# A change to a kernel

A Trainium2 kernel in raw Bass. Each change is traced through the code before it is run; then its result is given, and at the end why.

## The inputs

From the reference program:

~~~python
D_MODEL = 1024
BATCH = 1
SEQ = 256
DEPTH = 4
N_MIXERS = 3
EPS = 1e-6
D_FF = -(-8 * D_MODEL // (3 * 256)) * 256
FOURIER_GROUP = 128
N_FOURIER_GROUPS = D_MODEL // FOURIER_GROUP
S5_GROUP = 16
S5_GROUPS = D_MODEL // S5_GROUP
S5_STATE = 64
S5_DT_MIN = 1e-3
S5_DT_MAX = 1e-1
HEAD_DIM = 64
HEADS_PER_GROUP = D_MODEL // HEAD_DIM
DILATED_GROUPS = ((128, 1), (512, 4), (2048, 16))
N_ATTN_GROUPS = len(DILATED_GROUPS)
N_ATTN_HEADS = N_ATTN_GROUPS * HEADS_PER_GROUP
QKV_WIDTH = N_ATTN_GROUPS * 3 * HEADS_PER_GROUP * HEAD_DIM
ATTN_OUT = HEADS_PER_GROUP * HEAD_DIM
NUM_BUCKETS = 32
MAX_DISTANCE = 1024
N_LAYERS_A = (DEPTH + 2) // 3
N_LAYERS_B = (DEPTH + 1) // 3
N_LAYERS_C = DEPTH // 3
DEPTH_2 = 2
SSD_HEADS = 16
SSD_HEAD_DIM = 64
D_SSD = SSD_HEADS * SSD_HEAD_DIM
SSD_GROUPS = 2
SSD_STATE = 128
SSD_CONV = 4
SSD_CHUNK = 256
CONV_DIM = D_SSD + 2 * SSD_GROUPS * SSD_STATE
ATT_HEADS = 8
ATT_HEAD_DIM = 128
D_ATT = ATT_HEADS * ATT_HEAD_DIM
IDX_HEADS = 8
def setup_inputs(seed=0):
    out = dict(first_inputs(seed))
    for name, value in second_inputs(seed + 1).items():
        if name != "x":
            out[name + "_2"] = value
    return out
def setup_inputs(seed=0):
    import zlib
    import numpy as np
    out = dict(_drawn_inputs(seed))
    spreads = {}
    factors = {'s5_lambda_re': 34.821,
     'attn_q_gain': 4.033,
     'attn_k_gain': 4.183,
     'norm_ffn1_2': 5.644,
     'norm_mix_2': 2.824,
     'conv_b_2': 11.276,
     'ssd_norm_2': 19.682,
     'norm_ffn2_2': 7.997,
     'final_norm_2': 8.055,
     'd_skip_2': 8.0}
    for name, (base, spread) in spreads.items():
        noise = np.random.default_rng([zlib.crc32(name.encode()), seed]).standard_normal(out[name].shape)
        drawn = base * np.exp(spread * noise) if base else spread * noise
        out[name] = jnp.asarray(drawn.astype(out[name].dtype))
    for name, factor in factors.items():
        out[name] = (out[name] * factor).astype(out[name].dtype)
    return out
~~~

## The kernel

This version passes the check below. Parts that the changes do not touch are left out, as marked.

~~~python
import itertools
from contextlib import ExitStack
import numpy as np
import concourse.bass as bass
from concourse import mybir
from concourse.alu_op_type import AluOpType as ALU
F32 = mybir.dt.float32
F32R = mybir.dt.float32r
ACT = mybir.ActivationFunctionType
AX = mybir.AxisListType
P = 128
D = 1024
S = 256
KT = D // P
# ... lines 15 to 18 left out
SLOTS = 3
# ... lines 20 to 32 left out
BUCKETS = 32
# ... lines 34 to 46 left out
ROPE_I = E // 4
TAKEN = -3e38
LOG_TERMS = 8
S5_T = 8
S5_C = S // S5_T
S5_P = 16
# ... lines 53 to 69 left out
    for kind, i in todo:
        st = {"kind": kind, "i": i, "n0": panel, "xr": xr}
        if kind in ("norm", "final"):
# ... lines 73 to 96 left out
def build(nc, A, out, stop=None):
# ... lines 98 to 100 left out
    for n, (st, after) in enumerate(zip(stages, stages[1:] + [{}])):
# ... lines 102 to 104 left out
    with ExitStack() as ctx:
        def sb(name, shape, dt=F32):
            return ctx.enter_context(nc.sbuf_tensor(name, shape, dt))
        def sem(name):
            return ctx.enter_context(nc.semaphore(name))
        raw = sb("raw", [P, SLOTS, PANEL])
# ... lines 111 to 127 left out
        ident = sb("ident", [P, P])
# ... lines 129 to 131 left out
        bank = [psum[:, i, :] for i in range(8)]
        panel_loaded = [sem(f"panel_loaded{i}") for i in range(SLOTS)]
        hi_ready = sem("hi_ready")
        lo_ready = sem("lo_ready")
# ... lines 136 to 167 left out
        s5_fill = sem("s5_fill")
        s5_evac = sem("s5_evac")
# ... lines 170 to 178 left out
        s5_pair_ready = sem("s5_pair_ready")
        s5_z_part = sem("s5_z_part")
        s5_z_ready = sem("s5_z_ready")
        s5_w_part = sem("s5_w_part")
        s5_w_ready = sem("s5_w_ready")
# ... lines 184 to 189 stand in the diff
        s5_y_ready = sem("s5_y_ready")
        s5_hd_ready = sem("s5_hd_ready")
        s5_skip_ready = sem("s5_skip_ready")
# ... lines 193 to 286 left out
        DFT_E = S // 2 + 1
# ... lines 288 to 291 left out
        NC = 8
# ... lines 293 to 295 left out
            def take(cls, n):
                cls.at += n
                return arena[:, cls.at - n:cls.at]
        SLOT = 2 * NC * P
        LAGS = 2 * S5_T - 1
        z_flat = s5.take(2 * SLOT)
        s5.z = z_flat.rearrange("p (r c k) -> p r c k", r=2, c=S5_G)
        b_flat = s5.take(SLOT)
        s5.b = b_flat.rearrange("p (r c m) -> p r c m", r=2, c=S5_G)
        s5.c = s5.take(SLOT).rearrange("p (r c m) -> p r c m", r=2, c=S5_G)
        s5.pow = s5.take(2 * (S5_T + 1) * S5_G).rearrange("p (r k c) -> p r k c", r=2, k=S5_T + 1)
# ... lines 307 to 313 stand in the diff
        s5_n0 = next((st["n0"] for st in stages if st["kind"] == "s5"), 1)
        held = [raw[:, (s5_n0 + i) % SLOTS, :] for i in (0, 1, 2)]
        hidden_flat = hidden[:, :, :, :, :].rearrange("p a b t s -> p (a b t s)")
        s5.par = slot[6][:, 0:3 * S5_G].rearrange("p (r c) -> p r c", r=3)
        s5.t = [slot[6][:, (3 + i) * S5_G:(4 + i) * S5_G] for i in range(16)]
        s5.tb = slot[4].rearrange("p (r c m) -> p r c m", r=2, c=S5_G)
        s5.td = slot[5][:, 0:S5_G * S5_P].rearrange("p (c m) -> p c m", c=S5_G)
        def s5_factor(v):
# ... lines 322 to 333 stand in the diff
        s5.m = [hidden_flat[:, 512 + i * 256:512 + i * 256 + 2 * NC * PAIRS].rearrange("p (r c k) -> p r c k", r=2, c=NC) for i in range(2)]
        s5.q = s5.take(S5_G)
# ... lines 336 to 353 stand in the diff
        def s5_table(r, ahead, d, f):
            c0 = f * NC + d * NC // 2
            cols = slice(c0, c0 + NC // 2)
            if d == 0:
                tab = s5.pow[:, r, ahead:ahead + S5_T, cols]
            else:
                tab = s5.pow[:, r, S5_T - 1 + ahead:(ahead - 1 if ahead else None):-1, cols]
            return tab.rearrange("p k c -> p c k").unsqueeze(3).to_broadcast([P, NC // 2, S5_T, S5_P])
# ... lines 362 to 368 left out
        QK = 2 * NG
# ... lines 370 to 389 left out
            def take(cls, n):
                cls.at += n
                return arena[:, cls.at - n:cls.at]
# ... lines 393 to 419 left out
            def take(cls, n):
                cls.at += n
                assert cls.at <= arena.shape[1], cls.at
                return arena[:, cls.at - n:cls.at]
# ... lines 424 to 446 left out
        mx.raw = mx.take(CONV_T * (S + CONV - 1)).rearrange("p (c s) -> p c s", c=CONV_T)
# ... lines 448 to 475 left out
        RELUS = 8
# ... lines 477 to 493 left out
        def _(sp):
            sp.dma_start(x[:, :, :], A["x"].rearrange("(c p) t -> p c t", p=P)).then_inc(x_loaded, 16)
            sp.dma_start(gains[:, :], A["gains"]).then_inc(const_loaded, 16)
            sp.dma_start(ident[:, :], A["ident"]).then_inc(const_loaded, 16)
            sp.dma_start(s5.par, A["s5_lam"].rearrange("p (r c) -> p r c", r=3)).then_inc(const_loaded, 16)
            for n in range(SLOTS):
                sp.dma_start(raw[:, n, :], A["panels"][n]).then_inc(panel_loaded[n], 16)
            for dst, name in ((s5.b, "s5_b"), (s5.c, "s5_c")):
                sp.dma_start(dst, A[name].rearrange("p (r c m) -> p r c m", r=2, c=S5_G)).then_inc(s5_loaded, 16)
            sp.dma_start(s5.d, A["s5_d"]).then_inc(s5_loaded, 16)
            sp.dma_start(s5.pick, A["s5_pick"].rearrange("p (g n) -> p g n", g=2)).then_inc(s5_loaded, 16)
            rounds = (n_panels + 1 - SLOTS) // SLOTS
            def panel_rounds(first, count):
                with sp.Fori(0, count) as i:
                    for k in range(SLOTS):
                        sp.wait_ge(lo_ready, i * SLOTS + first * SLOTS + k + 1)
                        sp.dma_start(raw[:, k, :], A["panels"][bass.ds(i * SLOTS + (SLOTS + first * SLOTS + k), 1), :, :]
                                     .rearrange("o p n -> p (o n)")).then_inc(panel_loaded[k], 16)
            if any(st["kind"] == "s5" for st in stages):
                before = s5_n0 // SLOTS
                assert before * SLOTS + 1 == s5_n0
                panel_rounds(0, before)
# ... lines 516 to 524 stand in the diff
                panel_rounds(before + 1, rounds - before - 1)
            else:
                panel_rounds(0, rounds)
            for n in range(SLOTS * (rounds + 1), n_panels + 1):
                sp.wait_ge(lo_ready, n - SLOTS + 1)
                sp.dma_start(raw[:, n % SLOTS, :], A["panels"][n]).then_inc(panel_loaded[n % SLOTS], 16)
            if final:
                for b in range(4):
                    sp.wait_ge(h_ready, 4 * stages[-1]["whole"] + b + 1)
                    sp.dma_start(out.rearrange("(c p) t -> p c t", p=P)[:, 2 * b:2 * b + 2],
                                 h[:, 2 * b:2 * b + 2, :]).then_inc(stored, 16)
            else:
                sp.wait_ge(x_ready, stages[-1]["xr"] + 4)
                sp.dma_start(out.rearrange("(c p) t -> p c t", p=P), x[:, :, :]).then_inc(stored, 16)
            sp.wait_ge(stored, 64 if final else 16)
        S5_DEN, S5_ANGLE, S5_PREP = 3, 14, 49
        @block.gpsimd
        def _(pool):
# ... lines 543 to 667 left out
            def s5_mixer(st):
                pool.wait_ge(x_ready, st["xr"])
                for f in range(1, KT):
                    if f >= 2:
# ... lines 672 to 698 stand in the diff
                pool.wait_ge(e_made, 2)
                pool.dma_start(e_dram, da.e).then_inc(e_stored, 16)
            for st in stages:
                if st["kind"] == "s5":
                    s5_mixer(st)
                if st["kind"] == "dilated":
                    dilated_mixer(st)
                if st["kind"] == "mix":
# ... lines 707 to 709 left out
        def _(a):
            def split(n, i=None, per=0):
# ... lines 712 to 720 left out
                a.activation(w_hi[:, s, :], raw[:, s, :], ACT.Copy).then_inc(hi_ready, 1)
# ... lines 722 to 724 left out
            def norm(st):
                n = st["norm"]
                a.wait_ge(x_loaded, 16)
                if st["late"]:
# ... lines 729 to 731 left out
                    for b in range(4):
# ... lines 733 to 735 left out
                        for c in (2 * b, 2 * b + 1):
                            ins = a.activation(h_hi[:, c], x[:, c], ACT.Copy, scale=gains[:, n * KT + c:n * KT + c + 1])
                        ins.then_inc(h_hi_ready, 1)
# ... lines 739 to 755 left out
                if st["split"]:
                    for b in range(4):
                        a.wait_ge(h_ready, 4 * st["whole"] + b + 1)
                        a.activation(h_hi[:, 2 * b:2 * b + 2, :], h[:, 2 * b:2 * b + 2, :],
                                     ACT.Copy).then_inc(h_hi_ready, 1)
            def ffn(st):
# ... lines 762 to 767 left out
                def high(c, i=None):
                    if st["s5_follows"]:
                        a.wait_ge(act_ready, f * FFC + c + 1 if i is None else i * 2 + f * FFC + c + 1)
                        a.activation(act_hi[:, c % 2], act[:, c % 2], ACT.Copy).then_inc(act_hi_ready, 1)
# ... lines 772 to 783 left out
            def fourier(st):
                f = st["fourier"] = sum(q["kind"] == "fourier" for q in stages[:stages.index(st)])
                def even(g):
                    a.wait_ge(dft_ready, f * KT + g + 1)
                    a.activation(h[:, g, 0:DFT_E], bank[6 + g % 2][:, 0:DFT_E], ACT.Copy).then_inc(dft_even, 1)
                def high(b):
                    a.wait_ge(dft_full, f * KT + 2 * b + 2)
                    a.activation(h_hi[:, 2 * b:2 * b + 2], h[:, 2 * b:2 * b + 2], ACT.Copy).then_inc(dft_hi_ready, 1)
                for g in range(KT):
                    a.wait_ge(dft_tok_ready, f * KT + g + 1)
                    a.activation(dft_tok[:, g % 2, :, 0:2 * DFT_C], bank[4 + g % 2][:, :].rearrange(
                        "p (t n) -> p t n", t=2)[:, :, 0:2 * DFT_C], ACT.Copy).then_inc(dft_tok_copied, 1)
# ... lines 796 to 811 left out
            def s5_mixer(st):
                def factors(f):
                    if f < 2:
                        a.wait_ge(lo_ready, st["n0"] + 2 * f)
                    for q in range(4):
                        n = s5_use("T", f) + q
                        a.wait_ge(s5_fill, n + 1)
                        a.activation(s5.win[f % 2][:, 4 * q:4 * q + 4, :], s5_bank(n)[:, :].rearrange(
                            "p (m q) -> p m q", m=4), ACT.Copy).then_inc(s5_evac, 1)
# ... lines 821 to 832 stand in the diff
                    a.wait_ge(s5_fill, n + 1)
                    a.activation(s5.z[:, :, f * NC:(f + 1) * NC, :], s5_bank(n)[:, :].rearrange(
# ... lines 835 to 841 stand in the diff
                a.wait_ge(s5_u_ready, 1)
                for b in (0, 2):
# ... lines 844 to 858 stand in the diff
                a.wait_ge(s5_zeroed, 2)
                for n, f in enumerate(W_ORDER):
                    a.wait_ge(s5_z_ready, 1 + [lo <= f < hi for lo, hi in Z_FILL].index(True))
                    if n >= 2:
                        a.wait_ge(s5_out_ready, n - 1)
                    for d in range(2):
                        for e in range(2):
                            half = slice(e * S5_N, (e + 1) * S5_N)
                            z = s5.z[half, :, f * NC + 4 * d:f * NC + 4 * d + 4, :]
                            at = e * S5_C + 1 - d
                            a.activation(s5.zbd[half, n % 2, :, 4 * d:4 * d + 4, at:at + S5_C - 1],
                                         z[:, :, :, 0:S5_C - 1] if d == 0 else z[:, :, :, S5_C - 2::-1],
                                         ACT.Copy).then_inc(s5_spread, 1)
                for b in range(4):
# ... lines 873 to 875 left out
                    a.activation(h_hi[:, 2 * b:2 * b + 2, :], h[:, 2 * b:2 * b + 2, :], ACT.Copy).then_inc(s5_g_hi_ready, 1)
# ... lines 877 to 884 left out
            def dilated_mixer(st):
                n0 = st["n0"]
                def evacuate(p):
# ... lines 888 to 899 left out
                    else:
                        if hb >= 2:
                            a.wait_ge(o_ready, UNITS * (hb - 1))
                        for m in range(2):
                            ins = a.activation(da.v[:, hb % 2, i - QK, m], b[:, m * S:(m + 1) * S], ACT.Copy,
                                               scale=da.rstd[:, m:m + 1])
                        ins.then_inc(v_copied, 1)
                    if i % 2 == 0 and 2 <= i <= QK:
# ... lines 908 to 916 left out
                        for qt in range(2):
                            ins = a.activation(rq[:, :, qt], ss_q[:, :, qt], ACT.Sqrt, bias=da.eps[:, 0, qt:qt + 1])
                        ins.then_inc(qk_rms_ready, 1)
                        if c >= 4:
                            a.wait_ge(qk_ready, c - 2)
                        for qt in range(2):
                            ins = a.activation(rk[:, :, qt], ss_k[:, :, qt], ACT.Sqrt, bias=da.eps[:, 1, qt:qt + 1],
                                               scale=1.0 / E)
                        ins.then_inc(qk_rms_ready, 1)
# ... lines 926 to 929 left out
                def copy_p(u):
# ... lines 931 to 933 left out
                    a.activation(da.pt[:, u % 2], bank[6][:, :], ACT.Copy).then_inc(pt_copied, 1)
                def copy_o(u):
                    _, head, _, _, qt = da_unit(u)
                    a.wait_ge(o_ready, u + 2)
                    a.activation(h[:, head // 2, qt::2], bank[7][:, 0:P], ACT.Copy).then_inc(o_copied, 2)
                def upper(b):
                    a.wait_ge(o_copied, UNITS * (b + 1))
                    a.activation(h_hi[:, 2 * b:2 * b + 2, :], h[:, 2 * b:2 * b + 2, :], ACT.Copy).then_inc(o_hi_ready, 1)
# ... lines 942 to 1143 left out
        def _(v):
# ... lines 1145 to 1151 left out
            def late_lo(st, b):
                n = st["norm"]
                v.wait_ge(h_hi_ready, 4 * st["hs"] + b + 1)
                for c in (2 * b, 2 * b + 1):
                    ins = v.scalar_tensor_tensor(h_lo[:, c], x[:, c], gains[:, n * KT + c:n * KT + c + 1],
                                                 h_hi[:, c].bitcast(F32), ALU.mult, ALU.subtract)
                ins.then_inc(h_lo_ready, 1)
            def norm(st):
# ... lines 1160 to 1180 left out
                for b in range(5):
                    if b < 4:
                        for c in (2 * b, 2 * b + 1):
                            ins = v.scalar_tensor_tensor(h[:, c, :], x[:, c, :], gains[:, n * KT + c:n * KT + c + 1],
# ... lines 1185 to 1191 left out
            def ffn(st):
# ... lines 1193 to 1200 left out
                def hidden(c, p, i=None):
# ... lines 1202 to 1213 left out
                    v.tensor_tensor(act_lo[:, b], act[:, b], act_hi[:, b].bitcast(F32),
                                    ALU.subtract).then_inc(act_lo_ready, 1)
# ... lines 1216 to 1262 left out
            def fourier(st):
                f = st["fourier"]
                def low(b):
                    v.wait_ge(dft_hi_ready, f * KT // 2 + b + 1)
                    v.tensor_tensor(h_lo[:, 2 * b:2 * b + 2], h[:, 2 * b:2 * b + 2],
                                    h_hi[:, 2 * b:2 * b + 2].bitcast(F32), ALU.subtract).then_inc(dft_lo_ready, 1)
                for g in range(KT):
                    v.wait_ge(dft_even, f * KT + g + 1)
                    half, odd = h[:, g, 1:DFT_E - 1], bank[6 + g % 2][:, DFT_E:S]
                    v.tensor_tensor(h[:, g, S - 1:DFT_E - 1:-1], half, odd, ALU.subtract)
                    v.tensor_tensor(half, half, odd, ALU.add).then_inc(dft_full, 1)
# ... lines 1274 to 1283 left out
            def s5_product(out_, m, k, f, ahead, sem_part, sem_done, n):
                if n:
                    v.wait_ge(sem_done, n)
                for d in range(2):
                    tab = [s5_table(r, ahead, d, f) for r in range(2)]
                    mm = [s5_over_rows(m[:, r], d, f) for r in range(2)]
                    re, im = s5_part(out_[:, 0], d), s5_part(out_[:, 1], d)
                    tmp = s5.tmp.rearrange("p r c (k m) -> p r c k m", k=S5_T)
# ... lines 1292 to 1297 left out
                    v.tensor_tensor(tmp[:, 1], tab[1], mm[0], ALU.mult).then_inc(sem_part, 1)
# ... lines 1299 to 1302 left out
                    ins = v.tensor_tensor(im, im, tmp[:, 1], ALU.add if k > 0 else ALU.subtract)
                    ins.then_inc(sem_part if d == 0 else sem_done, 1)
# ... lines 1305 to 1309 left out
            def s5_w(f):
                return s5_product(s5.w[f], s5.c, -1, f, 1, s5_w_part, s5_w_ready, W_DVE.index(f))
            def s5_first():
# ... lines 1313 to 1330 left out
                v.tensor_tensor(b[:, 1], tb[:, 1], td, ALU.subtract).then_inc(s5_b_step, 1)
# ... lines 1332 to 1337 left out
            def steps(gen, count=None):
                for _ in itertools.islice(gen, count):
                    pass
            def s5_mixer(st):
# ... lines 1342 to 1352 left out
                def pair_inputs(f):
                    v.wait_ge(s5_evac, s5_use("I", f) + 1)
                    if f:
                        v.wait_ge(s5_pair_ready, f)
                    cols = slice(f * NC, (f + 1) * NC)
                    z = s5.z[:, :, cols]
                    pair(z[:, :, :, 0:2 * PAIRS:2], z[:, :, :, 1:2 * PAIRS + 1:2],
                         *chunk_factor(cols, s5.pow[:, 0, S5_T], s5.rot), s5.m, s5_pair_part, s5_pair_ready, f)
                last_v = s5_v(V_ORDER[-1])
                v.wait_ge(s5_fill, s5_use("K", 1) + 1)
                steps(last_v, 6)
                v.wait_ge(lo_ready, st["n0"] + 1)
                v.wait_ge(s5_u_ready, 1)
                for b in (1, 3):
# ... lines 1367 to 1380 stand in the diff
                v.tensor_tensor(s5.q, im, im, ALU.mult)
                v.tensor_tensor(tabs[:, 0], re, re, ALU.mult).then_inc(s5_sq_part, 1)
                v.scalar_tensor_tensor(tabs[:, 1], re, -2.0, im, ALU.mult, ALU.mult)
# ... lines 1384 to 1387 left out
                v.tensor_tensor(tabs[:, 0], tabs[:, 0], s5.q, ALU.subtract).then_inc(s5_step, 1)
                pair_inputs(KT - 1)
                v.wait_ge(s5_pair_ready, KT)
# ... lines 1391 to 1394 left out
                for k in range(3, 2 * PAIRS, 2):
# ... lines 1396 to 1398 left out
                    v.wait_ge(s5_step, n + 1)
                    v.tensor_tensor(z1, z1, m1, ALU.add).then_inc(s5_step, 1)
                    v.wait_ge(s5_step, n + 3)
# ... lines 1402 to 1407 stand in the diff
                    cols = slice(lo * NC, hi * NC)
                    z = s5.z[:, :, cols]
                    m = [bank[b][:, 0:2 * (hi - lo) * NC * PAIRS].rearrange("p (r c k) -> p r c k", r=2, k=PAIRS) for b in (4, 6)]
                    pair(z[:, :, :, 1:2 * PAIRS:2], z[:, :, :, 2:2 * PAIRS + 1:2],
                         *chunk_factor(cols, tabs_z[:, 0], tabs_z[:, 1:3]), m, s5_z_part, s5_z_ready, i)
                def copy_y(b):
# ... lines 1414 to 1425 stand in the diff
                    for tb in range(4):
# ... lines 1427 to 1432 stand in the diff
                                    h_hi[:, 2 * b:2 * b + 2, :].bitcast(F32), ALU.subtract).then_inc(s5_g_lo_ready, 1)
                for k in range(4):
# ... lines 1435 to 1447 left out
            def dilated_mixer(st):
# ... lines 1449 to 1458 left out
                def scale_k(p):
# ... lines 1460 to 1466 left out
                    for m in range(2):
                        ins = v.tensor_tensor(k[:, m], k[:, m], bank[5][:, m * S:(m + 1) * S].rearrange(
                            "p (z j) -> p z j", z=2), ALU.mult)
                    ins.then_inc(qk_ready, 1)
                def bias(u):
# ... lines 1472 to 1481 left out
                    for g, tile in enumerate(tiles):
                        cols = slice(at, at + tile.shape[1] * P)
                        at = cols.stop
                        ins = v.scalar_tensor_tensor(da.sc[:, u % 3, cols].rearrange("p (z j) -> p z j", j=P),
                                                     da_bank(u)[:, cols].rearrange("p (z j) -> p z j", j=P),
                                                     da.rq[:, hb % 2, g, m, qt, e:e + 1], tile, ALU.mult, ALU.add)
                    ins.then_inc(sc_biased, 1)
# ... lines 1489 to 1499 left out
                def lower(b):
                    v.wait_ge(o_hi_ready, b + 1)
                    v.tensor_tensor(h_lo[:, 2 * b:2 * b + 2, :], h[:, 2 * b:2 * b + 2, :],
                                    h_hi[:, 2 * b:2 * b + 2, :].bitcast(F32), ALU.subtract).then_inc(o_lo_ready, 1)
# ... lines 1504 to 1533 left out
            def mixer(st):
# ... lines 1535 to 1556 left out
                def turn(r):
# ... lines 1558 to 1561 left out
                    tmp = mx.rot[:, r, 0:heads * S].rearrange("p (h s) -> p h s", h=heads)
# ... lines 1563 to 1567 left out
                    tt(part, part, tmp, ALU.add).then_inc(rope_done, 1)
                def add_scores(us):
                    for u in us:
# ... lines 1571 to 1574 left out
                        if hd == 0:
                            v.wait_ge(mix_step, n_steps)
                            ins = ts(sco, mx.relu[:, u % RELUS, 0:keys], mx.wi[:, qt, hd:hd + 1], None, ALU.mult)
                        else:
                            v.wait_ge(idx_added, n)
                            ins = stt(sco, mx.relu[:, u % RELUS, 0:keys], mx.wi[:, qt, hd:hd + 1], sco, ALU.mult, ALU.add)
                        ins.then_inc(idx_added, 1)
# ... lines 1582 to 1746 left out
        def _(t):
# ... lines 1748 to 1751 left out
            def mm6(o, w, xin, start, stop):
                for xi, wi in ((0, 0), (1, 0), (0, 1)):
                    for m in range(2):
                        last = t.matmul(o[m], w[m][wi], xin[xi], start=start and xi + wi + m == 0, stop=stop and wi == 1,
                                        skip_group_check=True)
# ... lines 1757 to 1766 left out
            def project(n, j, i=None, per=0, parts=None, o=None, frees=False, led=None):
                t.wait_ge(lo_ready, n + 1 if i is None else i * per + n + 1)
# ... lines 1769 to 1802 left out
            def ffn(st):
                n0, f = st["n0"], st["ffn"]
                def down(c, p, i=None):
                    def at(val, per):
                        return val if i is None else i * per + val
                    t.wait_ge(lo_ready, at(p + 1, 6))
# ... lines 1809 to 1834 left out
            def fourier(st):
# ... lines 1836 to 1848 left out
                for g in range(KT):
# ... lines 1850 to 1855 left out
                    for c, to in ((0, slice(0, DFT_E)), (1, slice(DFT_E, S))):
                        for m in range(2):
                            for up in range(2):
                                at = DFT_E + up * DFT_O if c else 0
                                last = t.matmul(bank[6 + g % 2][up * E:(up + 1) * E, to],
                                                dft_tok[:, g % 2, m, c * DFT_C + 1 - up:c * DFT_C + 1 - up + E],
# ... lines 1862 to 1865 left out
            def s5_mixer(st):
                half = [slice(0, S5_N), slice(S5_N, P)]
                def take(n):
# ... lines 1869 to 1875 stand in the diff
                    for q in range(4):
                        to = take(s5_use("T", f) + q)
                        for m in range(4):
                            r, c = divmod(4 * q + m, NC)
                            last = t.transpose(to[:, m * P:(m + 1) * P], s5.v[f][:, r, c, :], ident[:, :])
                        last.then_inc(s5_fill, 1)
                def lags(f):
                    to = take(s5_use("K", f))
                    t.wait_ge(s5_cbd_loaded[f % 2], 16 * (f // 2 + 1))
                    for d in (1, 0):
                        at = 0 if d else (S5_T - 1) * S5_P
                        for r in range(2):
                            for pair in range(4):
                                rows = slice(pair * 2 * S5_P, (pair + 1) * 2 * S5_P)
                                c = d * 4 + pair
                                last = t.matmul(to[rows, at:at + P], s5.cbd[f % 2][:, r, c, :], s5.v[f][:, r, c, :],
                                                start=(d == 1 and r == 0), stop=(d == 0 and r == 1),
                                                skip_group_check=True)
                    last.then_inc(s5_fill, 1)
                def toeplitz(f):
                    t.wait_ge(s5_evac, s5_use("K", f) + 1)
                    for q in range(2):
# ... lines 1898 to 1904 stand in the diff
                    to = take(s5_use("I", f))
                    for r in range(2):
                        for c in range(NC):
                            for e in range(2):
                                rhs = s5.u[:, c % 4, e, f, :] if c < 4 else s5.u[:, c % 4, e, f, ::-1]
                                last = t.matmul(to[half[e], (r * NC + c) * S5_C:(r * NC + c + 1) * S5_C],
                                                s5.win[f % 2][:, r * NC + c, half[e]], rhs, start=True, stop=True)
                    last.then_inc(s5_fill, 1)
                def within(f):
# ... lines 1914 to 1922 stand in the diff
                            for b in range(4):
                                rows = slice(b * 32, (b + 1) * 32)
                                for tb in range(4):
                                    i = S5_T - 1 - (2 * tb + k)
                                    last = t.matmul(bank[b][tb * 32:(tb + 1) * 32, g * S:(g + 1) * S],
                                                    s5.pick[rows, g, (1 - k) * S5_P:(3 - k) * S5_P],
                                                    h[rows, :, i::S5_T],
                                                    start=(g + k == 0), stop=(g + k == 2), skip_group_check=True)
                    last.then_inc(s5_u_ready, 1)
                def carried(n, f):
                    if f in W_POOL:
                        t.wait_ge(s5_wp_ready, W_POOL.index(f) + 1)
                    else:
                        t.wait_ge(s5_w_ready, W_DVE.index(f) + 1)
# ... lines 1937 to 1944 left out
                    last.then_inc(s5_out_ready, 1)
                def channels_of_y(v):
                    t.wait_ge(s5_y_copied, v + 1)
                    t.wait_ge(s5_z_ready, len(Z_FILL))
                    if v:
                        t.wait_ge(s5_skip_ready, 4 * v)
                    for k in range(2):
                        for g in range(2):
                            for tb in range(4):
                                rows = slice(tb * 32, (tb + 1) * 32)
                                for b in range(4):
                                    at = k * S + v * 2 * S5_C
                                    last = t.matmul(bank[4 + tb][b * 32:(b + 1) * 32, at:at + 2 * S5_C],
                                                    s5.pick[rows, k, (1 - g) * S5_P:(3 - g) * S5_P],
                                                    s5.y[rows, 2 * v:2 * v + 2, 2 * b + g, :],
                                                    start=(v + g + k == 0), stop=(v == 3 and g + k == 2), skip_group_check=True)
# ... lines 1961 to 1967 stand in the diff
                t.wait_ge(h_ready, 4 * st["whole"] + 4)
# ... lines 1969 to 1985 stand in the diff
                             zeros[:, :].unsqueeze(1).to_broadcast([P, 2, P]), start=True, stop=True)
                for p in range(8):
# ... lines 1988 to 1990 left out
            def project_tokens(n, o, tokens):
                t.wait_ge(lo_ready, n + 1)
# ... lines 1993 to 1997 left out
            def dilated_mixer(st):
# ... lines 1999 to 2079 left out
                def output(k, tiles):
                    t.wait_ge(lo_ready, n0 + 36 + k + 1)
# ... lines 2082 to 2121 left out
            def mixer(st):
# ... lines 2123 to 2131 left out
                def accumulate(p, k, tile, tiles=range(KT)):
                    t.wait_ge(lo_ready, n0 + p + 1)
# ... lines 2134 to 2296 left out
def dft_order():
    half = P // 2
    return np.concatenate([np.arange(1, half), [0, half], np.arange(P - 1, half, -1)])
def lay_out(inp):
# ... lines 2301 to 2348 left out
    def turned(rot):
        half = rot // 2
# ... lines 2351 to 2357 left out
    for half in (0, E):
        a["turn_i"][half:half + ROPE_I, half:half + ROPE_I] = turned(ROPE_I)
        freq[half:half + ROPE_I, 1] = np.tile(freqs(ROPE_I), 2)
# ... lines 2361 to 2372 left out
    half = BUCKETS // 2
# ... lines 2374 to 2417 left out
~~~

## The check

Each version is built for the chip and then run in the instruction-level simulator with its race detector on. The run must end, and the outputs must be finite and agree with the reference within bounds. A version can fail by a data race, a semaphore race, a deadlock, NaN or inf, wrong values, a read of memory that it has not written, or a refusal by the build. The simulator fills memory that was never written with NaN and refuses most reads of bytes that still belong to an earlier tile. The race detector takes semaphore waits and drains, with what follows from them, as order. Queue order serves between TensorE's matmuls and transposes, except in the row-tile case below; on another engine it does not order a compute instruction's write after an earlier compute instruction's read, whatever the distance. It also counts as data races, when nothing orders them, two engines on one PSUM bank and 32-partition quadrant, reads included; two matmuls from different row tiles of one tiling mode into one bank and quadrant; and two Pool instructions in which different Q7 cores both read or both write the same 16 partitions, the cores being counted from each operand's start partition. A wait on an engine's compute instruction covers its earlier compute instructions. Most reads of SBUF or PSUM bytes last written under another tensor's name are refused, padding included.

## Change 1, to the kernel above

~~~diff
--- before.py
+++ after.py
@@ -184,6 +184,7 @@
         s5_wp_part = sem("s5_wp_part")
         s5_wp_ready = sem("s5_wp_ready")
         s5_out_ready = sem("s5_out_ready")
+        s5_within_done = sem("s5_within_done")
         s5_zeroed = sem("s5_zeroed")
         s5_spread = sem("s5_spread")
         s5_y_copied = sem("s5_y_copied")
@@ -307,7 +308,7 @@
         s5.rot = s5.take(2 * S5_G).rearrange("p (r c) -> p r c", r=2)
         s5.d = s5.take(KT)
         s5.pick = s5.take(2 * 3 * S5_P).rearrange("p (g n) -> p g n", g=2)
-        s5.kc = s5.take(LAGS * S5_P)
+        first_kc = s5.take(LAGS * S5_P)
         cbd_flat = s5.take(2 * NC * 2 * S5_P)
         slot = [z_flat[:, 0:SLOT], z_flat[:, SLOT:2 * SLOT]] + [s5.take(SLOT) for _ in range(5)]
         assert s5.at <= arena.shape[1], s5.at
@@ -322,12 +323,15 @@
             return v.rearrange("p (r c m) -> p r c m", r=2, c=NC)
         s5.v = [s5_factor(v) for v in (slot[0], slot[1], slot[0], slot[4], slot[5], slot[6], slot[2], slot[3])]
         s5.v[2] = z_flat.rearrange("p (r n) -> p r n", r=2)[:, :, SLOT // 2:].rearrange("p r (c m) -> p r c m", c=NC)
-        s5.w = [s5_factor(v) for v in (b_flat, slot[4], slot[5], slot[6], slot[2], slot[3], held[2], held[0])]
+        s5.w = [s5_factor(v) for v in (b_flat, slot[4], slot[5], slot[3], held[2], slot[6], slot[2], held[0])]
         s5.win = [v.rearrange("p (m q) -> p m q", m=2 * NC) for v in (held[2], held[1])]
         s5.u = held[0].rearrange("p (b g f c) -> p b g f c", b=4, g=2, f=KT)
         s5.y = held[1].rearrange("p (f g c) -> p f g c", f=KT, g=KT)
         s5.cbd = [v.rearrange("p (r c n) -> p r c n", r=2, c=NC) for v in (cbd_flat, hidden_flat[:, 0:2 * NC * 2 * S5_P])]
-        s5.tc = hidden_flat[:, 1024:2048].rearrange("p (g i m) -> p g i m", g=KT, i=S5_T)
+        s5.tc = [slot[2][:, i * 1024:(i + 1) * 1024].rearrange("p (g i m) -> p g i m", g=KT, i=S5_T) for i in range(2)]
+        s5.kc = [first_kc] + [hidden_flat[:, 1024 + i * S:1024 + i * S + LAGS * S5_P] for i in range(4)] + \
+            [slot[6][:, i * S:i * S + LAGS * S5_P] for i in range(3)]
+        s5.pool_tmp = cbd_flat
         s5.tmp = rope[:, :, :].rearrange("p r s -> p (r s)").rearrange("p (r c m) -> p r c m", r=2, c=NC // 2)
         s5.zbd = hidden_flat.rearrange("p (b r c n) -> p b r c n", b=2, r=2, c=NC)
         PAIRS = S5_C // 2 - 1
@@ -336,18 +340,21 @@
         assert s5.at <= arena.shape[1], s5.at
         V_ORDER = (0, 1, 3, 4, 5, 6, 7, 2)
         S5_EARLY = 7
-        W_POOL = (5, 6, 7)
-        W_DVE = (0, 1, 2, 3, 4)
+        W_POOL = (3, 4, 5)
+        W_DVE = (0, 1, 2, 6, 7)
         Z_FILL = ((0, 1), (1, 2), (2, 4), (4, 6), (6, 8))
         W_ORDER = tuple(range(KT))
         def s5_use(kind, f):
             if kind == "I":
-                return 12 + 8 * f if f < KT - 1 else 63
-            if f == 0:
-                return {"T": 0, "K": 4, "C": 5}[kind]
-            return 8 * f + {"T": -1, "K": 3, "C": 5}[kind]
+                return 10 + 6 * f if f < KT - 1 else 47
+            if kind == "C":
+                return S5_INPUTS + 2 * f
+            if f < 2:
+                return 5 * f + {"T": 0, "K": 4}[kind]
+            return 6 * f + {"T": -1, "K": 3}[kind]
+        S5_INPUTS = 48
         def s5_bank(n):
-            return bank[4 + (n + 1) % 4]
+            return bank[4 + (n + 1) % 4] if n < S5_INPUTS else bank[4 + 2 * (n % 2)]
         def s5_y_at(f, g, n):
             at = f % 2 * S + g * S5_C
             return bank[f // 2][:, at:at + n * S5_C]
@@ -516,9 +523,9 @@
                 for n in range(s5_n0 + 2, s5_n0 + 5):
                     sp.wait_ge(lo_ready, n - SLOTS + 1)
                     if n == s5_n0 + 2:
-                        sp.wait_ge(s5_out_ready, W_ORDER.index(6) + 1)
+                        sp.wait_ge(s5_out_ready, W_ORDER.index(5) + 1)
                     if n == s5_n0 + 3:
-                        sp.wait_ge(s5_out_ready, W_ORDER.index(7) + 1)
+                        sp.wait_ge(s5_within_done, 1)
                     if n == s5_n0 + 4:
                         sp.wait_ge(s5_y_ready, 4)
                     sp.dma_start(raw[:, n % SLOTS, :], A["panels"][n]).then_inc(panel_loaded[n % SLOTS], 16)
@@ -672,27 +679,36 @@
                         pool.wait_ge(s5_fill, s5_use("K", f - 2) + 1)
                     pool.dma_start(s5.cbd[f % 2], A["s5_cbd"][f].rearrange("p (r c n) -> p r c n", r=2, c=NC)
                                    ).then_inc(s5_cbd_loaded[f % 2], 16)
-                pool.wait_ge(s5_w_ready, len(W_DVE))
                 pool.wait_ge(s5_pair_ready, KT)
+                step = 0
                 for n, f in enumerate(W_POOL):
-                    pool.wait_ge(s5_fill, {5: s5_use("K", 7), 6: s5_use("I", 6), 7: s5_use("I", KT - 1)}[f] + 1)
+                    if f == 5:
+                        pool.wait_ge(s5_within_done, 1)
+                    else:
+                        pool.wait_ge(s5_fill, s5_use(*{3: ("K", 7), 4: ("I", 6)}[f]) + 1)
                     if n:
                         pool.wait_ge(s5_wp_ready, n)
                     for d in range(2):
                         tab = [s5_table(r, 1, d, f) for r in range(2)]
                         cc = [s5_over_rows(s5.c[:, r], d, f) for r in range(2)]
-                        w, tmp = s5.w[f], s5.tmp.rearrange("p r c (k m) -> p r c k m", k=S5_T)
+                        w, tmp = s5.w[f], s5.pool_tmp.rearrange("p (c k m) -> p c k m", c=NC // 2, k=S5_T)
                         w_re, w_im = s5_part(w[:, 0], d), s5_part(w[:, 1], d)
                         pool.tensor_tensor(w_re, tab[0], cc[0], ALU.mult)
+                        pool.tensor_tensor(tmp, tab[1], cc[1], ALU.mult).then_inc(s5_wp_part, 1)
                         pool.tensor_tensor(w_im, tab[0], cc[1], ALU.mult)
-                        pool.tensor_tensor(tmp[:, 0], tab[1], cc[1], ALU.mult)
-                        pool.tensor_tensor(tmp[:, 1], tab[1], cc[0], ALU.mult).then_inc(s5_wp_part, 1)
-                        pool.wait_ge(s5_wp_part, 3 * n + 2 * d + 1)
-                        pool.tensor_tensor(w_re, w_re, tmp[:, 0], ALU.add)
-                        ins = pool.tensor_tensor(w_im, w_im, tmp[:, 1], ALU.subtract)
-                        ins.then_inc(s5_wp_part if d == 0 else s5_wp_ready, 1)
+                        pool.wait_ge(s5_wp_part, step + 1)
+                        pool.tensor_tensor(w_re, w_re, tmp, ALU.add).then_inc(s5_wp_part, 1)
+                        pool.wait_ge(s5_wp_part, step + 2)
+                        pool.tensor_tensor(tmp, tab[1], cc[0], ALU.mult).then_inc(s5_wp_part, 1)
+                        pool.wait_ge(s5_wp_part, step + 3)
+                        ins = pool.tensor_tensor(w_im, w_im, tmp, ALU.subtract)
+                        step += 3
                         if d == 0:
-                            pool.wait_ge(s5_wp_part, 3 * n + 2)
+                            step += 1
+                            ins.then_inc(s5_wp_part, 1)
+                            pool.wait_ge(s5_wp_part, step)
+                        else:
+                            ins.then_inc(s5_wp_ready, 1)
             if any(st["kind"] == "s5" for st in stages):
                 s5_prepare()
             if dilated:
@@ -821,12 +837,12 @@
                 def lags(f):
                     n = s5_use("K", f)
                     a.wait_ge(s5_fill, n + 1)
-                    a.activation(s5.kc, s5_bank(n)[:, 0:LAGS * S5_P], ACT.Copy).then_inc(s5_evac, 1)
+                    a.activation(s5.kc[f], s5_bank(n)[:, 0:LAGS * S5_P], ACT.Copy).then_inc(s5_evac, 1)
                 def toeplitz(f):
                     for q in range(2):
                         n = s5_use("C", f) + q
                         a.wait_ge(s5_fill, n + 1)
-                        a.activation(s5.tc[:, :, 4 * q:4 * q + 4, :].rearrange("p g i m -> p i g m"), s5_bank(n)[:, :].rearrange(
+                        a.activation(s5.tc[f % 2][:, :, 4 * q:4 * q + 4, :].rearrange("p g i m -> p i g m"), s5_bank(n)[:, :].rearrange(
                             "p (i g m) -> p i g m", i=4, g=KT), ACT.Copy).then_inc(s5_evac, 1)
                 def inputs(f):
                     n = s5_use("I", f)
@@ -835,7 +851,6 @@
                         "p (r c k) -> p r c k", r=2, c=NC), ACT.Copy).then_inc(s5_evac, 1)
                 factors(0)
                 lags(0)
-                toeplitz(0)
                 factors(1)
                 lags(1)
                 a.wait_ge(lo_ready, st["n0"] + 1)
@@ -844,15 +859,18 @@
                     a.activation(s5.u[:, b].rearrange("p g f c -> p (g f c)"), bank[b][:, :], ACT.Copy).then_inc(s5_u_copied, 1)
                 for f in range(KT):
                     inputs(f)
-                    if f + 1 < KT:
-                        toeplitz(f + 1)
                     if f + 2 < KT:
                         factors(f + 2)
                         lags(f + 2)
-                a.wait_ge(s5_pair_ready, KT)
-                for b in range(2):
+                for f in range(KT):
+                    toeplitz(f)
+                def clear(b):
                     a.activation(s5.zbd[:, b].rearrange("p r c n -> p (r c) n"), zeros[:, 0:2 * S5_C].bitcast(F32).unsqueeze(
                         1).to_broadcast([P, 2 * NC, 2 * S5_C]), ACT.Copy).then_inc(s5_zeroed, 1)
+                a.wait_ge(s5_pair_ready, KT)
+                a.wait_ge(s5_within_done, 1)
+                clear(0)
+                clear(1)
                 for f in range(KT):
                     a.activation(h[:, f], h[:, f], ACT.Copy, scale=s5.d[:, f:f + 1]).then_inc(s5_hd_ready, 1)
                 a.activation(warm[:, :], eps[:, :], ACT.Gelu_apprx_tanh)
@@ -1367,14 +1385,19 @@
                     v.tensor_copy(s5.u[:, b].rearrange("p g f c -> p (g f c)"), bank[b][:, :]).then_inc(s5_u_copied, 1)
                 steps(last_v)
                 v.wait_ge(s5_v_ready, KT)
-                for n, f in enumerate(W_DVE):
-                    if n:
-                        v.wait_ge(s5_fill, s5_use("K", n + 2) + 1)
-                    steps(s5_w(f))
-                    pair_inputs(n)
-                for f in range(len(W_DVE), KT - 1):
-                    pair_inputs(f)
-                v.wait_ge(s5_evac, 63)
+                pair_inputs(0)
+                steps(s5_w(0))
+                pair_inputs(1)
+                pair_inputs(2)
+                v.wait_ge(s5_fill, s5_use("K", 3) + 1)
+                steps(s5_w(1))
+                pair_inputs(3)
+                pair_inputs(4)
+                v.wait_ge(s5_fill, s5_use("K", 4) + 1)
+                steps(s5_w(2))
+                pair_inputs(5)
+                pair_inputs(6)
+                v.wait_ge(s5_evac, S5_INPUTS)
                 tabs = bank[5][:, 0:7 * S5_G].rearrange("p (i c) -> p i c", i=7)
                 tabs_z = bank[7][:, 0:3 * S5_G].rearrange("p (i c) -> p i c", i=3)
                 re, im = s5.pow[:, 0, S5_T], s5.pow[:, 1, S5_T]
@@ -1402,6 +1425,7 @@
                     v.tensor_tensor(z1, z1, m2, ALU.add).then_inc(s5_step, 1)
                     n += 4
                     v.wait_ge(s5_step, n)
+                v.wait_ge(s5_evac, s5_use("C", KT))
                 for i, (lo, hi) in enumerate(Z_FILL):
                     if i:
                         v.wait_ge(s5_z_ready, i)
@@ -1414,12 +1438,7 @@
                     v.wait_ge(s5_out_ready, max(W_ORDER.index(2 * b), W_ORDER.index(2 * b + 1)) + 1)
                     v.tensor_copy(s5.y[:, 2 * b:2 * b + 2].rearrange("p f g c -> p (f g c)"),
                                   bank[b][:, :]).then_inc(s5_y_copied, 1)
-                v.wait_ge(lo_ready, st["n0"] + 2)
-                copy_y(0)
-                copy_y(1)
-                for b in range(4):
-                    if b in (1, 3):
-                        copy_y(2 if b == 1 else 3)
+                def add_y(b):
                     tiles = slice(2 * b, 2 * b + 2)
                     v.wait_ge(s5_hd_ready, 2 * b + 2)
                     v.wait_ge(s5_y_ready, b + 1)
@@ -1427,6 +1446,21 @@
                         hv = h[:, tiles, :].rearrange("p f (c t) -> p t f c", t=S5_T)[:, 2 * tb:2 * tb + 2]
                         yv = bank[4 + tb][:, :].rearrange("p (t f c) -> p t f c", t=2, f=KT)[:, :, tiles]
                         v.tensor_tensor(hv, yv, hv, ALU.add).then_inc(s5_skip_ready, 1)
+                v.wait_ge(lo_ready, st["n0"] + 2)
+                w6, w7 = s5_w(6), s5_w(7)
+                v.wait_ge(s5_within_done, 1)
+                steps(w6, 6)
+                copy_y(0)
+                steps(w6)
+                copy_y(1)
+                add_y(0)
+                steps(w7, 6)
+                add_y(1)
+                copy_y(2)
+                steps(w7)
+                add_y(2)
+                copy_y(3)
+                add_y(3)
                 for b in range(4):
                     v.wait_ge(s5_g_hi_ready, b + 1)
                     v.tensor_tensor(h_lo[:, 2 * b:2 * b + 2, :], h[:, 2 * b:2 * b + 2, :],
@@ -1869,7 +1903,7 @@
                     if n == 3:
                         t.wait_ge(rms_ready, st["hn"] + 1)
                     if n >= 4:
-                        t.wait_ge(s5_evac, n - 3)
+                        t.wait_ge(s5_evac, n - 3 if n < S5_INPUTS else max(n - 1, S5_INPUTS))
                     return s5_bank(n)
                 def factors(f):
                     t.wait_ge(s5_v_ready, V_ORDER.index(f) + 1)
@@ -1898,7 +1932,7 @@
                         to = take(s5_use("C", f) + q)
                         for i in range(4):
                             last = t.transpose(to[:, i * P:(i + 1) * P],
-                                               s5.kc[:, (4 * q + i) * S5_P:(4 * q + i) * S5_P + P], ident[:, :])
+                                               s5.kc[f][:, (4 * q + i) * S5_P:(4 * q + i) * S5_P + P], ident[:, :])
                         last.then_inc(s5_fill, 1)
                 def inputs(f):
                     t.wait_ge(s5_evac, s5_use("T", f) + 4)
@@ -1914,9 +1948,11 @@
                     t.wait_ge(s5_evac, s5_use("C", f) + 2)
                     for g in range(KT):
                         for up in range(2):
-                            t.matmul(s5_y_at(f, g, 1)[half[up]], s5.tc[:, g, 4 * up:4 * up + 4].rearrange("p i m -> p (i m)"),
-                                     s5.u[:, g // 2, g % 2, f, :], start=(f % 2 == 0 and g == 0), stop=False,
-                                     skip_group_check=True)
+                            last = t.matmul(s5_y_at(f, g, 1)[half[up]], s5.tc[f % 2][:, g, 4 * up:4 * up + 4].rearrange("p i m -> p (i m)"),
+                                            s5.u[:, g // 2, g % 2, f, :], start=(f % 2 == 0 and g == 0), stop=False,
+                                            skip_group_check=True)
+                    if f == KT - 1:
+                        last.then_inc(s5_within_done, 1)
                 def rows_of_u():
                     for g in range(2):
                         for k in range(2):
@@ -1961,7 +1997,6 @@
                     last.then_inc(s5_y_ready, 1)
                 factors(0)
                 lags(0)
-                toeplitz(0)
                 factors(1)
                 lags(1)
                 t.wait_ge(s5_loaded, 64)
@@ -1969,17 +2004,19 @@
                 rows_of_u()
                 t.wait_ge(s5_u_copied, 4)
                 for f in range(KT):
-                    within(f)
                     inputs(f)
-                    if f + 1 < KT:
-                        toeplitz(f + 1)
                     if f + 2 < KT:
                         factors(f + 2)
                         lags(f + 2)
+                toeplitz(0)
+                for f in range(KT):
+                    if f + 1 < KT:
+                        toeplitz(f + 1)
+                    within(f)
                 for n, f in enumerate(W_ORDER):
                     carried(n, f)
-                    if n in (4, 5, 6):
-                        channels_of_y(n - 4)
+                    if n in (3, 4, 6):
+                        channels_of_y({3: 0, 4: 1, 6: 2}[n])
                 channels_of_y(3)
                 for _ in range(12):
                     t.matmul(bank[3][:, 0:S].rearrange("p (a m) -> p a m", m=P), zeros[:, :],
~~~

### Trace

1. Hunks in order.
- Semaphore `s5_within_done` is added.
- `s5.kc` becomes `first_kc`, same size.
- `s5.w` is remapped: w3=slot[3], w4=held[2], w5=slot[6], w6=slot[2], w7=held[0]. `s5.tc` is now two halves of slot[2]. `s5.kc` becomes eight buffers (first_kc, four in hidden from 1024, three in slot[6]). `pool_tmp` is cbd_flat.
- `W_POOL` is (3,4,5) and `W_DVE` is (0,1,2,6,7). `s5_use` and `s5_bank` are renumbered.
- SP: the gates for panels n0+2 and n0+3 change.
- Pool: the `s5_w_ready` wait goes, the fill gates are new, and the w steps use one temporary.
- ACT: all `toeplitz` work moves after the inputs, and `clear` gains a wait.
- DVE: the w/pair order changes, w6 and w7 move late, and bank gates for C are added.
- PE: the `take` gate, kc[f], tc[f%2], the increment of `s5_within_done`, the new order, and `channels_of_y` at n=3, 4, 6.

2. Does the numbering match the issue order?
- PE issues T0 (0-3), K0 (4), T1 (5-8), K1 (9), I0 (10), T2 (11-14), K2 (15), I1 (16), and so on.
- `s5_use` gives T1=5, K1=9, I0=10, T2=11, K2=15, I1=16.
- At the end T7=41-44, K7=45, I6=46, I7=47. Then C0=48,49 up to C7=62,63.
- ACT evacuates in the same order: `inputs(f)`, `factors(f+2)`, `lags(f+2)`, then the toeplitz loop. The numbering agrees.

3. Are the banks safe at the seam?
- Use 47 is in bank 4 (48%4=0) and use 48 is in bank 4. `take(48)` waits for evac max(47,48)=48, so use 47 has been read out.
- `take(49)` is bank 6 and waits 48. `take(50)` is bank 4 again and waits 49, which is use 48 evacuated.
- DVE puts `tabs` in bank 5 and `tabs_z` in bank 7 after `v.wait_ge(s5_evac, S5_INPUTS)`. The C uses touch only 4 and 6.
- The z step's m in banks 4 and 6 comes after `v.wait_ge(s5_evac, s5_use("C", KT))`, which is 64, the total. No two engines meet in one bank here.

4. Can tc or kc clobber live data?
- tc is in slot[2], which is also v6. The first write is ACT's C0, after fill 49, so T6 and K6 have been read.
- ACT writes tc[0] for f=2 after fill of C2. PE issues toeplitz(2) after within(0), and matmuls complete in program order.
- kc[5..7] are in slot[6], which is v5. ACT writes kc[5] after fill K5+1, PE's last read of v5.
- kc[1..4] occupy hidden 1024 to 2032, clear of cbd[1] (0-512) and m (512-1008). Each toeplitz read ends at 7*16+128=240, the buffer's length.
- `clear` waits for pair_ready 8 and `s5_within_done`, so the overlaid zbd comes after kc, cbd and m. These close.

5. Is Pool's temporary free?
- cbd_flat is last read by K6. Pool's first gate is K7+1=46, after it.
- The view has 4*8*16=512 elements, the size of cbd_flat.
- Each half makes tmp, waits `step + 1`, adds, waits `step + 2`, rewrites tmp, waits `step + 3`, subtracts. For d=0 step then becomes 4 and is waited. For d=1 it becomes 7, and the last increment goes to `s5_wp_ready`, which the next n waits on.
- The counts close: 7 increments of `s5_wp_part` per f.
- w3 in slot[3] (v7) waits K7. w4 in held[2] (win[0]) waits I6, its last reader. w5 in slot[6] waits `s5_within_done`. All are covered.
- Removing the `s5_w_ready` wait leaves nothing shared, since `s5.tmp` is now DVE's alone.

6. Are DVE's w buffers free?
- w1 is slot[4] (v3), gated by K3+1. w2 is slot[5] (v4), gated by K4+1.
- w6 is slot[2] (tc) and w7 is held[0] (u). Both follow `v.wait_ge(s5_within_done, 1)`, after the last matmul that reads them. Against the earlier readers these are sound.

7. Does the late order deadlock?
- carried 0-3 need w0-w2 and Pool's w3. channels 0 at n=3 needs `copy_y(0)`, which waits out 2.
- carried 4 and channels 1 need skip 4 from `add_y(0)`, which waits y_ready 1. carried 5 needs Pool.
- `copy_y(2)` waits out 6, and w7 finishes after it. carried 6 needs w_ready 4, which is w6, already complete.
- channels 2 needs copy 3 and skip 8, then carried 7 needs w_ready 5. `copy_y(3)` waits out 8. No cycle appears.

8. Who writes the held buffers next? SP refills them.
- held[i] is `raw[:, (s5_n0 + i) % SLOTS, :]`. Panel n0+2 goes to held[2], n0+3 to held[0], n0+4 to held[1].
- n0+2 waits `s5_out_ready` 6. w4 is read by carried(4), count 5, so it is covered.
- n0+4 waits y_ready 4, after the last read of y in held[1].
- n0+3 waits lo_ready n0+1 and then `sp.wait_ge(s5_within_done, 1)`. The old wait was `W_ORDER.index(7) + 1`, which is 8.
- Is held[0] free once within is done? u is finished, but the new `s5.w` list still ends in `held[0]`, so w7 lives there. It is not free.

9. The real numbers for that DMA.
- SP has passed out_ready ≥ 6 (from n0+2), which means carried(5) is complete, and within_done = 1.
- DVE starts `steps(w7, 6)` after `add_y(0)`, and runs the remaining `steps(w7)` after `copy_y(2)`, itself gated by out_ready 6. That is the same count that releases SP.
- The rest of w7's writes and all of carried(7)'s reads therefore lie beyond every wait SP performs. DVE in turn waits on nothing from that DMA before writing w7.
- PE's carried(7) waits `s5_w_ready` 5, which says nothing about `panel_loaded`.
- The DMA on held[0] is unordered with both the DVE writes of w7 and the PE reads.

10. Weighing. The numbering, banks, kc, tc, Pool temporary and late handshake all close. The panel n0+3 load into held[0] against w7 does not, and it holds on every schedule, since no wait links them. On chip it could also give wrong values, but the race detector would report first. The forecast is a data race on raw slot held[0] between SP's DMA and w7's DVE and TensorE accesses.

Verdict before the run: it fails with a data race (chance of passing: 3 in 100).

### Result

The version failed with a data race.

~~~text
RaceCondition: Single-core race (core 0)
WRITE(raw) without proper synchronization with prior op WRITE(raw) which is DVE instruction #422, but this WRITE is only synchronized with DVE instructions through #417. The current op is SDMA packets on HWDGE queue of SP (qSPDynamicHW) engines 0,1,2,3,4,5,6,7,8,9,10,11,12,13,14,15 (#48 on engine 0).
Prior Instruction I-3981 : DVE TensorTensor wait:S[s5_w_part]>=13 out=[dt.float32@raw_set+2048:[[6144, 128], [1, 512]]] in=[dt.float32@raw_set+2048:[[6144, 128], [1, 512]], dt.float32@rope_set:[[1024, 128], [1, 512]]] op=AluOpType.add 
Current Instruction I-105 :  SP DMACopy wait:S[s5_within_done]>=1 out=[dt.float32@raw_set+2048:[[6144, 128], [1, 2048]]] in=[dt.float32@in_panels_set+10485760:[[2048, 128], [1, 2048]]] queue=qSPDynamicHW mode=Copy oob_is_err=True cce_op=AluOpType.bypass single_packet=False ant_dge_precooked=True  update:S[panel_loaded1]+=16
~~~

## Trying a fix

Step 9 of the trace found this. DVE #422 is I-3981, the add at `s5_w_part` 13 (3 * 4 + 1), hence w7. DMA I-105 refills that `held[0]`, at `raw_set+2048`, after `s5_within_done` 1, synchronized only through DVE #417. It needs carried(7)'s completion, `s5_out_ready` 8.

~~~diff
--- before.py
+++ after.py
@@ -526,5 +526,5 @@
                         sp.wait_ge(s5_out_ready, W_ORDER.index(5) + 1)
                     if n == s5_n0 + 3:
-                        sp.wait_ge(s5_within_done, 1)
+                        sp.wait_ge(s5_out_ready, W_ORDER.index(7) + 1)
                     if n == s5_n0 + 4:
                         sp.wait_ge(s5_y_ready, 4)
~~~

Count 8 of `s5_out_ready` follows carried(7), which waited for `s5_w_ready` 5, so both the DVE writes and the TensorE reads of w7 precede the refill; the reads of u precede it too. w4 stays covered by count 6. Nothing printed before carried(7) needs panel n0+3, so no cycle appears. The remaining risk is a later fault in the reordered banks, factors or left-out lines that this race hid. Chance of passing: 85 in 100.

The patched version passed the check.

The pass confirms that count 8 of `s5_out_ready` orders the refill after w7's writes and reads; the patched version was not run on a chip. It cures the fault with the wait the kernel had before the change, giving up only the earlier gate for panel n0+3; the rest of the change stays. Waiting for `s5_y_ready` 4 would also cover w7, with more order than needed. The patch was tested only together with the rest of the change.

## Why change 1 failed

The check's text decides it: the race detector takes waits and drains, with what follows from them, as order, and none of these orders the refill after w7. Before the change, SP's wait for `W_ORDER.index(7) + 1` protected w7's slot.

A chip is exposed too: the Trainium skill's DMA page says that any semaphore wait for a DMA happens on the issuing sequencer before dispatch. SP's waits in the failing version do not cover w7, so w7 or the panel can be overwritten.

The trace in hindsight. Steps 8 and 9 decided it and hold on the slot, the engines and the missing wait.

Step 7 is off in "carried 4 and channels 1 need skip 4": the printed lines of `carried` 4 wait for `s5_wp_ready` 2, and `channels_of_y(1)` is the one that waits for `s5_skip_ready` 4. Its conclusion stands.

Step 9 understates the range with "The rest of w7's writes": no wait of SP covers any of w7's writes, and the reported one is an add of the d = 0 half.

Part of `carried` and of the product generator is left out. The patched version's pass supports the closures on banks, `kc`, `tc` and the late handshake, in the simulator only.

To carry over. When a change moves scratch data between reused load slots or changes a refill gate, list for each slot its last writer and last reader under the new map, and check that each refill's wait covers both, not only those of an earlier tenant.
